# A change to a kernel

A Trainium2 kernel in Tile for eight cores. Each change is traced through the code before it is run; then its result is given, and at the end why.

## The inputs

From the reference program:

~~~python
D_MODEL = 1024
BATCH = 1
SEQ = 128
DEPTH = 2
DEC_BATCH = 1
DEC_SEQ = 512
PAST_LEN = 256
GRID_W = 64
HEAD_DIM = 64
N_Q_HEADS = 8
N_KV_HEADS = 2
GQA_GROUP = N_Q_HEADS // N_KV_HEADS
ATTN_WIDTH = N_Q_HEADS * HEAD_DIM
KV_WIDTH = N_KV_HEADS * HEAD_DIM
CONV_WIDTH = D_MODEL // 2
CONV_K = 3
POOL_WIDTH = D_MODEL // 2
POOL_WINDOWS = (2, 4, 8, 16)
POOL_GROUP = POOL_WIDTH // len(POOL_WINDOWS)
MIX_WIDTH = CONV_WIDTH + ATTN_WIDTH
EVEN_IN = 3 * CONV_WIDTH + ATTN_WIDTH + 2 * KV_WIDTH
ODD_IN = ATTN_WIDTH + 2 * KV_WIDTH + POOL_WIDTH
EVEN_SPLITS = (CONV_WIDTH, 2 * CONV_WIDTH, 3 * CONV_WIDTH, 3 * CONV_WIDTH + ATTN_WIDTH, 3 * CONV_WIDTH + ATTN_WIDTH + KV_WIDTH)
ODD_SPLITS = (ATTN_WIDTH, ATTN_WIDTH + KV_WIDTH, ATTN_WIDTH + 2 * KV_WIDTH)
Q_BLOCK = 128
WINDOW = 128
D_FF = 2816
N_EXPERTS = 8
TOP_K = 2
D_FF_EXPERT = 1024
ROPE_THETA = 10000.0
EPS = 1e-6
N_EVEN = (DEPTH + 1) // 2
N_ODD = DEPTH // 2
kernel_name = 'hybrid_flow_prefix_trunk'
~~~

The reference program's inputs, by name, type and shape, before any split over the cores:

~~~text
x_prompt: bfloat16 [1, 128, 1024]
x_sample: bfloat16 [1, 512, 1024]
cache_k: bfloat16 [1, 2, 2, 256, 64]
cache_v: bfloat16 [1, 2, 2, 256, 64]
c: bfloat16 [1, 1024]
c_ctx: bfloat16 [1024]
norm1: bfloat16 [2, 1024]
norm2: bfloat16 [2, 1024]
w_mod: bfloat16 [2, 1024, 6144]
b_mod: bfloat16 [2, 6144]
ev_w_in: bfloat16 [1, 1024, 2304]
ev_conv: bfloat16 [1, 3, 512]
ev_q_norm: bfloat16 [1, 64]
ev_k_norm: bfloat16 [1, 64]
ev_w_out: bfloat16 [1, 1024, 1024]
od_w_in: bfloat16 [1, 1024, 1280]
od_q_norm: bfloat16 [1, 64]
od_k_norm: bfloat16 [1, 64]
od_sink: bfloat16 [1, 8]
od_pool_w: bfloat16 [1, 4, 128, 128]
od_pool_scale: bfloat16 [1, 512]
od_w_out: bfloat16 [1, 1024, 1024]
ffn_w1: bfloat16 [1, 1024, 2816]
ffn_w3: bfloat16 [1, 1024, 2816]
ffn_w2: bfloat16 [1, 2816, 1024]
moe_router: bfloat16 [1, 1024, 8]
moe_router_b: bfloat16 [1, 8]
moe_w1: bfloat16 [1, 8, 1024, 1024]
moe_w3: bfloat16 [1, 8, 1024, 1024]
moe_w2: bfloat16 [1, 8, 1024, 1024]
~~~

## The kernel

This version passes the check below. Parts that the changes do not touch are left out, as marked.

~~~python
import numpy as np
import ml_dtypes
from concourse import mybir, bass
BF = mybir.dt.bfloat16
F32 = mybir.dt.float32
F16 = mybir.dt.float16
I32 = mybir.dt.int32
U32 = mybir.dt.uint32
AL = mybir.AluOpType
AF = mybir.ActivationFunctionType
AX = mybir.AxisListType
EPS = 1e-6
R8 = ("core_a", "core_b", "hbm")
NEG = -1e30
def input_shard_spec():
    return {
        "x_prompt": (None, None, R8),
        "x_sample": (None, None, R8),
        "cache_k": (None, None, "core_a", None, None),
        "cache_v": (None, None, "core_a", None, None),
        "norm1": (None, R8),
        "norm2": (None, R8),
# ... lines 23 to 35 left out
TAGS = {'zqk0': 'zqk', 'zqk1': 'zqk', 'zb0': 'zb', 'zb1': 'zb', 'zsq0': 'zsq', 'zsq1': 'zsq', 'rq0': 'rq', 'rq1': 'rq', 't10': 't1', 't11': 't1', 't20': 't2', 't21': 't2', 'qT0': 'qT', 'qT1': 'qT', 'dg0': 'dg', 'dg1': 'dg', 'pkv0': 'pkv', 'pkv1': 'pkv', 'pov0': 'pov', 'pov1': 'pov', 'pks0': 'pks', 'pks1': 'pks', 'pok0': 'pok', 'pok1': 'pok', 'rc0': 'rc', 'rc1': 'rc', 'tbkv0': 'tbkv', 'tbkv1': 'tbkv', 'rbca': 'b0', 'rbcb': 'b1', 'rbcc': 'b0', 'rbcd': 'b1', 'X0': 'xa', 'X2': 'xa', 'X1': 'xb', 'X3': 'xb', 'E00': 'e0', 'E01': 'e1', 'E02': 'e2', 'E03': 'e3', 'E10': 'e0', 'E11': 'e1', 'El0': 'e2', 'El1': 'e3', 'rbcf0': 'b1', 'rbcm0': 'b1', 'sq00': 'sq', 'sq01': 'sq', 'sq10': 'sq', 'sq11': 'sq'}
for _n in ('zqk0', 'zqk1', 'rq0', 'rq1', 'z1', 'z2', 'rc0', 'rc1', 'cvv', 'U', 't10', 't11', 't20', 't21', 'a32', 'fo'):
    TAGS[_n] = 'f'
for _i in range(3):
    TAGS[f'hf{_i}'] = f'hm{_i}'
for _i in range(4):
    TAGS[f'pay{_i}'] = 'pay'
TAGS['mp0'] = TAGS['mp1'] = TAGS['fb'] = 'mp'
TAGS['wo3'] = 'we3'
TAGS['wokv'] = 'wekv'
TAGS['gc'] = 'ga'
TAGS['zsq0'] = TAGS['zsq1'] = 'sq'
TAGS['dT'] = 'cgb'
TAGS['xd'] = 'bgb'
TAGS['tbv1'] = 'tbkv'
BUFS = {'f': 7, 'pay': 2}
def _constants():
    c = {}
    c["ident"] = np.eye(128)
    c["ones"] = np.ones((128, 128))
    blk = np.zeros((128, 128))
    blk[:64, :64] = 1.0 / 64
    blk[64:, 64:] = 1.0 / 64
    c["blk"] = blk
    rt = np.zeros((128, 128))
    for b in range(2):
        for a in range(2):
            for j in range(16):
                i0 = b * 64 + a * 32 + j
                i1 = i0 + 16
                rt[i1, i0] = -1.0
                rt[i0, i1] = 1.0
    c["rt"] = rt
    t = np.arange(512)
    inv = 10000.0 ** (-np.arange(16) / 16.0)
    pos = np.stack([t // 64, t % 64], 0)
    ang = np.zeros((64, 512))
    for a in range(2):
        for h in range(2):
            for j in range(16):
                ang[a * 32 + h * 16 + j] = pos[a] * inv[j]
    ang = np.concatenate([ang, ang], 0)
    c["cos"] = np.cos(ang)
    c["sin"] = np.sin(ang)
    i = np.arange(128)
    c["mprev"] = np.where(i[None, :] >= i[:, None], 0.0, NEG)
    c["mnext"] = np.where(i[None, :] <= i[:, None], 0.0, NEG)
    names = ["ident", "ones", "blk", "rt", "cos", "sin", "mprev", "mnext"]
    off, o = {}, 0
    for n in names:
        off[n] = (o, c[n].shape[1])
        o += c[n].shape[1]
    big = np.concatenate([c[n].astype(np.float16 if n in ("cos", "sin", "rt") else ml_dtypes.bfloat16).view(np.uint16) for n in names], 1)
    bands = np.zeros((4, 128, 11, 128))
    def band(n, w):
        m = np.zeros((n, n))
        for tt in range(n):
            lo = min(max(tt - w // 2, 0), n)
            hi = min(max(tt - w // 2 + w, 0), n)
            m[lo:hi, tt] = 1.0 / (hi - lo)
            m[tt, tt] -= 1.0
        return m
    blocks = []
    for tt in range(4):
        for ss in (tt - 1, tt, tt + 1):
            if 0 <= ss < 4:
                blocks.append((tt, ss))
    for g, w in enumerate((2, 4, 8, 16)):
        m = band(512, w)
        for bi, (tt, ss) in enumerate(blocks):
            bands[g, :, bi] = m[ss * 128:(ss + 1) * 128, tt * 128:(tt + 1) * 128]
        bands[g, :, 10] = band(128, w)
    bands = bands.astype(ml_dtypes.bfloat16)
    ids = np.tile(np.arange(8, dtype=np.float32)[:, None, None], (1, 128, 1))
    return big, off, bands, blocks, ids
def kernel(tc, ins, outs):
    nc = tc.nc
    V, S, T, P, Y = nc.vector, nc.scalar, nc.tensor, nc.gpsimd, nc.sync
    pid = nc.partition_id()
    G8 = [list(range(8))]
    big, off, bands, blocks, ids = _constants()
    big_d = nc.inline_tensor(big, name="cst_big")
    bands_d = nc.inline_tensor(bands, name="cst_bands")
    ids_d = nc.inline_tensor(ids, name="cst_ids")
    SEG = ((0, 512, 0), (512, 640, 1))
    with tc.sbuf_pool(name="sb", bufs=1) as sb, tc.psum_pool(name="ps", bufs=4) as psp:
        def tl(shape, dt, name):
            tag = TAGS.get(name, name)
            return sb.tile(list(shape), dt, name=name, tag=tag, bufs=BUFS.get(tag, 1))
        cnt = [0]
        def ps(dt=F32):
            cnt[0] += 1
            n = 1024 if dt == F32 else 2048
            return psp.tile([128, n], dt, tag="s2", name=f"ps{cnt[0]}")
# ... lines 130 to 143 left out
        SYNC = mybir.DependencyInfo(mybir.DependencyClass.Sync, mybir.DependencyReason.DATA)
        def ld(out, in_, eng=None):
            d = (eng or Y).dma_start(out=out, in_=in_)
            if gate[0] is not None:
                tc.add_manual_dep(d.ins, gate[0].ins.name, SYNC, reason="load after exchange")
            return d
# ... lines 150 to 152 left out
        wms = [sb.tile([128, 8, 6, 128], BF, tag="wm", name=f"wm{l}") for l in range(2)]
        def load_mod(l, a):
            ld(wms[l][:, :, a, :], ins["w_mod"][l].rearrange("(p k) (a c) -> p k a c", p=128, a=6)
               [:, :, a, bass.ds(pid * 128, 128)])
        load_mod(0, 1)
        load_mod(0, 0)
        cst = tl([128, big.shape[1]], mybir.dt.uint16, "cst")
        ld(cst[:, 0:512], big_d[:, 0:512], S)
        K = {n: cst[:, o:o + w].bitcast(F16 if n in ("cos", "sin", "rt") else BF) for n, (o, w) in off.items()}
# ... lines 162 to 176 left out
        wev = tl([128, 8, 64], BF, "wev")
# ... lines 178 to 182 left out
        gq = tl([128, 2], BF, "gq")
        ck = tl([128, 2, 2, 64], BF, "ck")
        cv = tl([128, 2, 2, 64], BF, "cv")
        cw = tl([64, 3], BF, "cw")
        kgb = tl([128, 2, 64], BF, "kgb")
        weo = tl([128, 8, 128], BF, "weo")
        wf = sb.tile([128, 8704], BF, tag="wbig", name="wf")
# ... lines 190 to 192 left out
        wo3 = tl([128, 8, 128], BF, "wo3")
        wot = tl([128, 8, 192], BF, "wot")
        wokv = tl([128, 8, 256], BF, "wokv")
        bnd = tl([128, 11, 128], BF, "bnd")
        poolw = tl([128, 64], BF, "poolw")
        psc = tl([64, 1], BF, "psc")
        snk = tl([128, 1], BF, "snk")
        woo = tl([128, 8, 128], BF, "woo")
        rw = tl([128, 8], BF, "rw")
        rb = tl([128, 8], BF, "rb")
        myid = tl([128, 1], F32, "myid")
        wx1 = tl([128, 8, 1024], BF, "wx1")
        wx3 = tl([128, 8, 1024], BF, "wx3")
        wx2 = sb.tile([128, 8, 1024], BF, tag="wbig", name="wx2")
        def load_pre():
            for l, (qn, kn) in enumerate((("ev_q_norm", "ev_k_norm"), ("od_q_norm", "od_k_norm"))):
                ld(gq[0:64, l:l + 1], ins[qn][0].unsqueeze(1), S)
                ld(gq[64:128, l:l + 1], ins[kn][0].unsqueeze(1), S)
            ld(cst[:, 512:], big_d[:, 512:], S)
            for l in range(2):
                ld(ck[:, l], ins["cache_k"][0, l, 0].rearrange("(j p) d -> p j d", p=128), S)
                ld(cv[:, l], ins["cache_v"][0, l, 0].rearrange("(j p) d -> p j d", p=128), S)
            ld(cw[:], ins["ev_conv"][0].rearrange("j c -> c j"), S)
        def load_g1():
            ld(we1[:, :, 0:64], evin[:, :, bass.ds(p64 + 512, 64)])
            ld(we2[:], evin[:, :, bass.ds(p64 + 1024, 64)])
            ld(we1[:, :, 64:128], evin[:, :, bass.ds(p64, 64)])
            eo = ins["ev_w_out"][0]
            ld(weo[0:64], eo[0:512, :].rearrange("(r p) c -> p r c", p=64))
            ld(weo[64:128], eo[512:1024, :].rearrange("(r p) c -> p r c", p=64))
            for a in range(2, 6):
                load_mod(0, a)
            ld(wekv[:], evin[:, :, 2048:2304])
            for l, kn in enumerate(("ev_k_norm", "od_k_norm")):
                ld(kgb[:, l], ins[kn][0].partition_broadcast(128))
            for k in range(0, 8, 4):
                ld(wf1[:, k:k + 4], ins["ffn_w1"][0].rearrange("(k p) c -> p k c", p=128)[:, k:k + 4])
                ld(wf3[:, k:k + 4], ins["ffn_w3"][0].rearrange("(k p) c -> p k c", p=128)[:, k:k + 4])
        def load_g2():
            ld(wf2[:, 0:2], ins["ffn_w2"][0, 0:256].rearrange("(k p) c -> p k c", p=128))
            ld(wf2[0:96, 2], ins["ffn_w2"][0, 256:352])
            for a in (1, 0, 2, 3, 4, 5):
                load_mod(1, a)
            ld(wo3[:, :, 0:64], odin[:, :, bass.ds(p64, 64)])
            ld(wo3[:, :, 64:128], odin[:, :, bass.ds(h64 + 512, 64)])
            ld(wot[:, :, 0:64], odin[:, :, bass.ds(h64 + 640, 64)])
            ld(wot[:, :, 64:192], odin[:, :, bass.ds((pid // 2) * 128 + 768, 128)])
            ld(bnd[:], bands_d[bass.ds(pid // 2, 1)].rearrange("o p b c -> p (o b) c"))
            ld(poolw[:], ins["od_pool_w"][0, 0])
            ld(psc[:], ins["od_pool_scale"][0].unsqueeze(1))
            ld(snk[:], ins["od_sink"][0].partition_broadcast(128))
            ld(rw[:], ins["moe_router"][0][bass.ds(pid * 128, 128), :])
            ld(rb[:], ins["moe_router_b"][0].partition_broadcast(128))
            ld(myid[:], ids_d[bass.ds(pid, 1)].rearrange("o p c -> p (o c)"))
        def load_g3():
            ld(wokv[:], odin[:, :, 512:768])
            oo = ins["od_w_out"][0]
            ld(woo[64:128], oo[0:512, :].rearrange("(r p) c -> p r c", p=64))
            ld(woo[0:64], oo[512:1024, :].rearrange("(r p) c -> p r c", p=64))
            for k in range(0, 8, 2):
                ld(wx1[:, k:k + 2], ins["moe_w1"][0, 0].rearrange("(k p) c -> p k c", p=128)[:, k:k + 2])
                ld(wx3[:, k:k + 2], ins["moe_w3"][0, 0].rearrange("(k p) c -> p k c", p=128)[:, k:k + 2])
            for k in range(0, 8, 2):
                ld(wx2[:, k:k + 2], ins["moe_w2"][0, 0].rearrange("(k p) c -> p k c", p=128)[:, k:k + 2])
        with tc.collective(replica_groups=G8, shared_outs=shared, sems=9) as cc:
            sems = list(cc.sems)
            def xchg(out, in_, i, **kw):
                inc = cc.remote_dma_broadcast_einops(out, in_, remote_sem=sems[i], **kw)
                cc.wait_inc(sems[i], inc, acquire=[out])
            cs = tl([128, 8, 2], BF, "cs")
            for i in range(2):
                S.activation(cs[:, :, i], cr[:, i], AF.Silu)
            pv = ps(BF)
            T.transpose(pv[:, 0:16], vr[:], ident[0:16, 0:16])
# ... lines 267 to 270 left out
            def do_mod(l, parts):
                pm = ps()
                for i, a in enumerate(parts):
                    for k in range(8):
                        T.matmul(pm[:, 2 * i:2 * i + 2], wms[l][:, k, a, :], cs[:, k, :], start=(k == 0), stop=(k == 7))
                a0, n = 6 * l + parts[0], len(parts)
                V.tensor_tensor(mod[:, a0:a0 + n, :], pm[:, 0:2 * n].rearrange("p (a c) -> p a c", c=2),
                                vt[:, a0:a0 + n].unsqueeze(2).to_broadcast([128, n, 2]), AL.add)
                for j, a in ((0, 1), (1, 4)):
                    if a in parts:
                        nn = vt[:, 12 + 2 * j + l:13 + 2 * j + l]
                        V.tensor_scalar(gsm[:, 2 * l + j, :], mod[:, 6 * l + a, :], 1.0, nn, AL.add, AL.mult)
            do_mod(0, [0, 1])
            X = [tl([128, 640], F32, f"X{i}") for i in range(4)]
            px = ps(BF)
            for t in range(5):
                T.transpose(px[:, t * 128:(t + 1) * 128], xt[:, t, :], ident)
            V.tensor_copy(X[0][:], px[:, 0:640])
            def gain_q(l):
                g = tl([128, 1], F32, f"gf{l}")
                V.tensor_copy(g[:], gq[:, l:l + 1])
                V.tensor_scalar_mul(g[0:64], g[0:64], 0.125)
                rtg = tl([128, 128], F16, f"rtg{l}")
                V.tensor_scalar_mul(rtg[:], K["rt"], g[:])
                cg = tl([128, 512], F16, f"cg{l}")
                V.tensor_scalar_mul(cg[:], K["cos"], g[:])
                return g, rtg, cg
            VT = [tl([128, 7, 65], F16, f"VT{l}") for l in range(2)]
            kT = [tl([65, 896], F16, f"kT{l}") for l in range(2)]
            gains = []
            cdg = tl([64, 3, 64], F16, "cdg")
            def setup_attn():
              gains.append(gain_q(0))
              gains.append(gain_q(1))
              cwf = tl([64, 3], F32, "cwf")
              P.tensor_copy(cwf[:], cw[:])
              for j in range(3):
                  P.tensor_scalar_mul(cdg[:, j], ident[0:64, 0:64], cwf[:, j:j + 1])
              for l in range(2):
                P.memset(VT[l][:, :, 64:65], 1.0)
                P.memset(kT[l][64:65, :], 1.0)
                P.tensor_copy(VT[l][:, 5:7, 0:64], cv[:, l])
                pk = ps(BF)
                for j in range(2):
                    T.transpose(pk[0:64, j * 128:(j + 1) * 128], ck[:, l, j, :], ident)
                V.tensor_copy(kT[l][0:64, 640:896], pk[0:64, 0:256])
            def make_A(xT, l, j, dst, si, pay):
                gs = gsm[:, 2 * l + j, :]
                sh = mod[:, 6 * l + 3 * j, :]
                for (a, b, c) in SEG:
                    S.activation(pay[:, a:b], xT[:, a:b], AF.Identity, scale=gs[:, c:c + 1])
                V.tensor_copy(pay[:, 640:642], sh)
                sq = tl([128, 640], BF, f"sq{l}{j}")
                V.tensor_tensor(sq[:], xT[:], xT[:], AL.mult)
                pq = ps()
                for t in range(5):
                    T.matmul(pq[:, t:t + 1], sq[:, t * 128:(t + 1) * 128], ones[:, 0:1], start=True, stop=True)
                V.tensor_copy(pay[:, 642:652].bitcast(F32), pq[:, 0:5])
                if j == 1 and l == 1:
                    a32 = tl([128, 640], F32, "a32")
                    for (a, b, c) in SEG:
                        V.tensor_scalar_mul(a32[:, a:b], xT[:, a:b], gs[:, c:c + 1])
                    rwf = tl([128, 8], F32, "rwf")
                    V.tensor_copy(rwf[:], rw[:])
                    pl = ps()
                    for t in range(5):
                        T.matmul(pl[:, t * 8:(t + 1) * 8], a32[:, t * 128:(t + 1) * 128], rwf[:], start=True, stop=True)
                    for c in range(2):
                        T.matmul(pl[:, 40 + 8 * c:48 + 8 * c], sh[:, c:c + 1].to_broadcast([128, 128]), rwf[:], start=True, stop=True)
                    V.tensor_copy(pay[:, 652:764].bitcast(F32), pl[:, 0:56])
                xchg(recv[dst].bitcast(mybir.dt.uint16), pay[:].bitcast(mybir.dt.uint16), si, repeat="R p f -> S p R f")
            def rsqrt(dst, x, n, name):
                y = tl([128, n], F32, "ny" + name)
                t_ = tl([128, n], F32, "nt" + name)
                V.tensor_scalar(y[:].bitcast(I32), x.bitcast(I32), -0.5, 1597463007.0, AL.mult, AL.add)
                for it in range(2):
                    V.tensor_tensor(t_[:], y[:], y[:], AL.mult)
                    V.scalar_tensor_tensor(t_[:], t_[:], -0.5, x, AL.mult, AL.mult)
                    V.scalar_tensor_tensor(dst if it == 1 else y[:], t_[:], 1.5, y[:], AL.add, AL.mult)
            def stats(g, name, n=5):
                st = tl([128, n], F32, "st" + name)
                gate[0] = V.tensor_reduce(st[:], g[:, :, 642:642 + 2 * n].bitcast(F32).rearrange("p r t -> p t r"), AX.X, AL.add)
                rs = tl([128, 5], F32, "rs" + name)
                x_ = tl([128, 5], F32, "sx" + name)
                V.tensor_scalar(x_[:], st[:, 0:5], 1.0 / 1024, EPS, AL.mult, AL.add)
                rsqrt(rs[:], x_[:], 5, name)
                r16 = tl([128, 5], F16, "rh" + name)
                V.tensor_copy(r16[:], rs[:])
                return st, rs, r16
            def bcast(r16, name):
                pr = ps()
                for t in range(5):
                    T.matmul(pr[:, t * 128:(t + 1) * 128], r16[:, t:t + 1].to_broadcast([128, 128]), ident, start=True, stop=True)
                rbc = tl([128, 640], F32, "rbc" + name)
                S.copy(rbc[:], pr[:, 0:640])
                return rbc
            def warm(src, n):
                p = ps()
                for i in range(n):
                    T.matmul(p[:, 0:512], src[:, 0:128], src[:, 0:512], start=True, stop=True)
            def proj(w, g, c0, m, nsh=2):
                p = ps()
                for k in range(8):
                    T.matmul(p[0:m, 0:512], w[:, k, c0:c0 + m], g[:, k, 0:512], start=(k == 0), stop=(k == 7))
                for k in range(8):
                    T.matmul(p[0:m, 512:640 + nsh], w[:, k, c0:c0 + m], g[:, k, 512:640 + nsh], start=(k == 0), stop=(k == 7))
                return p
            def biascol(p, m, name):
                b = tl([128, 2], F32, "bc" + name)
                S.copy(b[0:m], p[0:m, 640:642])
                return b
            def qk_prep(p, rbc, l):
                g, rtg, cg = gains[l]
                b = biascol(p, 128, f"qk{l}")
                z = tl([128, 640], F32, f"zqk{l}")
                V.tensor_tensor(z[:], p[:, 0:640], rbc[:], AL.mult)
                zb = tl([128, 640], F16, f"zb{l}")
                sq = tl([128, 640], BF, f"zsq{l}")
                for (a, bb, c) in SEG:
                    S.activation(sq[:, a:bb], z[:, a:bb], AF.Square, bias=b[:, c:c + 1])
                for (a, bb, c) in SEG:
                    S.activation(zb[:, a:bb], z[:, a:bb], AF.Identity, bias=b[:, c:c + 1])
                pn = ps()
                for t in range(5):
                    T.matmul(pn[:, 2 * t:2 * t + 2], sq[:, t * 128:(t + 1) * 128], blk[:, 0:65:64], start=True, stop=True)
                x_ = tl([128, 10], F32, f"qx{l}")
                V.tensor_scalar(x_[:], pn[:, 0:10], EPS, None, AL.add)
                r16 = tl([128, 5, 2], F16, f"qr{l}")
                rsqrt(r16[:].rearrange("p a b -> p (a b)"), x_[:], 10, f"q{l}")
                rq = ps()
                for t in range(5):
                    for hh in range(2):
                        T.matmul(rq[64 * hh:64 * hh + 64, t * 128:(t + 1) * 128], r16[:, t, hh:hh + 1].to_broadcast([128, 64]), ident, start=True, stop=True)
                prt = ps()
                T.matmul(prt[:, 0:512], rtg[:], zb[:, 0:512], start=True, stop=True)
                t1 = tl([128, 512], F32, f"t1{l}")
                P.tensor_tensor(t1[:], zb[:, 0:512], cg[:], AL.mult)
                t2 = tl([128, 512], F32, f"t2{l}")
                V.tensor_tensor(t2[:], prt[:, 0:512], K["sin"], AL.mult)
                V.tensor_tensor(t1[:], t1[:], t2[:], AL.add)
                qT = tl([65, 640], F16, f"qT{l}")
                V.tensor_tensor(kT[l][0:64, 0:512], t1[64:128], rq[64:128, 0:512], AL.mult)
                V.tensor_tensor(qT[0:64, 0:512], t1[0:64], rq[0:64, 0:512], AL.mult)
                V.scalar_tensor_tensor(kT[l][0:64, 512:640], zb[64:128, 512:640], g[64:128], rq[64:128, 512:640], AL.mult, AL.mult)
                V.scalar_tensor_tensor(qT[0:64, 512:640], zb[0:64, 512:640], g[0:64], rq[0:64, 512:640], AL.mult, AL.mult)
                return qT
            def tok_bias(g, w, n, name, conds=(0, 1)):
                p = ps()
                b = tl([128, len(conds), n], F32, "tb" + name)
                for i, c in enumerate(conds):
                    for k in range(8):
                        T.matmul(p[:, i * 512:i * 512 + n], g[:, k, 640 + c:641 + c].to_broadcast([128, 128]), w[:, k, :],
                                 start=(k == 0), stop=(k == 7))
                    S.copy(b[:, i], p[:, i * 512:i * 512 + n])
                return b
            def prompt_kv(g, wkv, rs, l):
                tb = tok_bias(g, wkv, 256, f"kv{l}", conds=(1,))
                p = ps()
                for k in range(8):
                    T.matmul(p[:, 0:256], g[:, k, 512:640], wkv[:, k, :], start=(k == 0), stop=(k == 7))
                z = tl([128, 256], F32, f"pkv{l}")
                V.scalar_tensor_tensor(z[:], p[:, 0:256], rs[:, 4:5], tb[:, 0], AL.mult, AL.add)
                ov = tl([128, 128], BF, f"pov{l}")
                V.tensor_copy(ov[:], z[:, 128:256])
                Y.dma_start(out=outs[3][0, l].rearrange("h t d -> t h d"), in_=ov[:].rearrange("p (h d) -> p h d", h=2))
                s2 = tl([128, 2, 64], F32, f"pks{l}")
                zk = z[:, 0:128].rearrange("p (h d) -> p h d", h=2)
                P.tensor_tensor(s2[:], zk, zk, AL.mult)
                r2 = tl([128, 2], F32, f"pkr{l}")
                V.tensor_reduce(r2[:], s2[:], AX.X, AL.add)
                V.tensor_scalar(r2[:], r2[:], 1.0 / 64, EPS, AL.mult, AL.add)
                r2b = tl([128, 2], F32, f"pkq{l}")
                rsqrt(r2b[:], r2[:], 2, f"p{l}")
                r2 = r2b
                ok = tl([128, 2, 64], BF, f"pok{l}")
                for h in range(2):
                    V.scalar_tensor_tensor(ok[:, h], z[:, h * 64:(h + 1) * 64], r2[:, h:h + 1], kgb[:, l], AL.mult, AL.mult)
                Y.dma_start(out=outs[2][0, l].rearrange("h t d -> t h d"), in_=ok[:])
            ACTE = AF.Exp
            def attn(l, qT, pay):
                k_ = kT[l]
                v_ = VT[l]
                odd = l == 1
                mxs = tl([128, 5], F16, f"mxs{l}")
                def qmax(qt):
                    p = ps()
                    lq = qT[0:64, qt * 128:(qt + 1) * 128]
                    if qt == 4:
                        n = 128
                        T.matmul(p[:, 0:128], lq, k_[0:64, 512:640], start=True, stop=True)
                    elif not odd:
                        n = 768
                        T.matmul(p[:, 0:512], lq, k_[0:64, 0:512], start=True, stop=True)
                        T.matmul(p[:, 512:768], lq, k_[0:64, 640:896], start=True, stop=True)
                    else:
                        n = 256
                        T.matmul(p[:, 0:256], lq, k_[0:64, 640:896], start=True, stop=True)
                        for kt in (qt - 1, qt, qt + 1):
                            if 0 <= kt < 4:
                                msk = {-1: "mprev", 0: None, 1: "mnext"}[kt - qt]
                                T.matmul(p[:, n:n + 128], lq, k_[0:64, kt * 128:(kt + 1) * 128], start=True, stop=msk is None)
                                if msk:
                                    T.matmul(p[:, n:n + 128], ident, K[msk], start=False, stop=True)
                                n += 128
                    V.tensor_reduce(mxs[:, qt:qt + 1], p[:, 0:n], AX.X, AL.max, negate=True)
                def qrow(a, b):
                    if odd:
                        V.tensor_scalar(mxs[:, a:b], mxs[:, a:b], nsk[:], None, AL.min)
                    p = ps()
                    for qt in range(a, b):
                        T.matmul(p[64:65, (qt - a) * 128:(qt - a + 1) * 128], mxs[:, qt:qt + 1], ident, start=True, stop=True)
                    S.copy(qT[64:65, a * 128:b * 128], p[64:65, 0:(b - a) * 128])
                ent = []
                def scores(keys, a, b, name):
                    w = (b - a) * 128
                    p = ps()
                    e = tl([128, len(keys) * w], F16, name)
                    for u, (kc, vs) in enumerate(keys):
                        T.matmul(p[:, u * w:(u + 1) * w], k_[:, kc:kc + 128], qT[:, a * 128:b * 128], start=True, stop=True)
                        ent.append((v_[:, vs, :], e, u * w, a, b - a))
                    n = len(keys) * w
                    S.activation(e[:, 0:n], p[:, 0:n], ACTE)
                loc = [(j * 128, j) for j in range(4)]
                ctx = [(640, 5), (768, 6)]
                qmax(0)
                qmax(1)
                qrow(0, 2)
                qmax(2)
                qmax(3)
                qmax(4)
                if not odd:
                    scores(loc, 0, 2, f"E{l}0")
                    scores(ctx, 0, 2, f"E{l}1")
                    qrow(2, 5)
                    scores(loc, 2, 4, f"E{l}2")
                    scores(ctx, 2, 4, f"E{l}3")
                else:
                    scores(ctx, 0, 2, f"E{l}0")
                    qrow(2, 5)
                    scores(ctx, 2, 4, f"E{l}1")
                    for kt in range(4):
# ... lines 512 to 514 left out
                        qs = slice(q0 * 128, q0 * 128 + w)
                        T.matmul(p[:, 0:w], k_[0:64, kt * 128:(kt + 1) * 128], qT[0:64, qs], start=True, stop=False)
                        for qt in range(q0, q1 + 1):
                            if qt != kt:
                                msk = "mnext" if qt == kt - 1 else "mprev"
                                T.matmul(p[:, (qt - q0) * 128:(qt - q0 + 1) * 128], K[msk], ident, start=False, stop=False)
                        T.matmul(p[:, 0:w], k_[64:65, 0:128], qT[64:65, qs], start=False, stop=True)
                        e = tl([128, 384], F16, f"El{kt}")
                        S.activation(e[:, 0:w], p[:, 0:w], ACTE)
                        ent.append((v_[:, kt, :], e, 0, q0, q1 - q0 + 1))
                scores([(512, 4)], 4, 5, f"Ep{l}")
                po = ps()
                for qt in range(5):
                    mine = [x for x in ent if x[3] <= qt < x[3] + x[4]]
                    for i, (vv, e, co, q0, nq) in enumerate(mine):
                        c0 = co + (qt - q0) * 128
                        T.matmul(po[:, qt * 65:(qt + 1) * 65], e[:, c0:c0 + 128], vv, start=(i == 0), stop=(i == len(mine) - 1))
                pov = po[:, 0:325].rearrange("p (t d) -> p t d", t=5)
                den = tl([128, 5], F32, f"den{l}")
                if odd:
                    V.tensor_scalar(den[:], mxs[:], snkf[:], None, AL.add)
                    S.activation(den[:], den[:], ACTE)
                    V.tensor_tensor(den[:], den[:], pov[:, :, 64], AL.add)
                    V.reciprocal(den[:], den[:])
                else:
                    V.reciprocal(den[:], pov[:, :, 64])
                oT = tl([128, 5, 64], BF, f"oT{l}")
                V.tensor_tensor(oT[:], pov[:, :, 0:64], den[:].unsqueeze(2).to_broadcast([128, 5, 64]), AL.mult)
                pt_ = ps(BF)
                for qt in range(5):
                    T.transpose(pt_[0:64, qt * 128:(qt + 1) * 128], oT[:, qt, :], ident)
                V.tensor_copy(pay[64:128, 0:640], pt_[0:64, 0:640])
            def out_proj(w, mx_, xo, xn, g1):
                p = ps()
                for r in range(8):
                    T.matmul(p[:, 0:512], w[:, r, :], mx_[:, r, 0:512], start=(r == 0), stop=(r == 7))
                for r in range(8):
                    T.matmul(p[:, 512:640], w[:, r, :], mx_[:, r, 512:640], start=(r == 0), stop=(r == 7))
                for (a, b, c) in SEG:
                    V.scalar_tensor_tensor(xn[:, a:b], p[:, a:b], g1[:, c:c + 1], xo[:, a:b], AL.mult, AL.add)
            pay0 = tl([128, 652], F16, "pay0")
            make_A(X[0], 0, 0, "ga", 0, pay0)
            load_pre()
            ga = recv["ga"]
            warm(pay0, 10)
            st, rs, r16 = stats(ga, "a")
            load_g1()
            setup_attn()
            p3 = proj(we3, ga, 0, 128)
            rbc = bcast(r16, "a")
            qT0 = qk_prep(p3, rbc, 0)
            tb = tok_bias(ga, wev, 64, "v0")
            pvv = ps()
            for t in range(5):
                for k in range(8):
                    T.matmul(pvv[:, t * 64:(t + 1) * 64], ga[:, k, t * 128:(t + 1) * 128], wev[:, k, :], start=(k == 0), stop=(k == 7))
            for t in range(5):
                V.scalar_tensor_tensor(VT[0][:, t, 0:64], pvv[:, t * 64:(t + 1) * 64], rs[:, t:t + 1], tb[:, int(t == 4)], AL.mult, AL.add)
            mp0 = tl([128, 640], BF, "mp0")
            p1 = proj(we1, ga, 0, 128)
            b1 = biascol(p1, 128, "c1")
            z1 = tl([128, 640], F32, "z1")
            V.tensor_tensor(z1[:], p1[:, 0:640], rbc[:], AL.mult)
            p2 = proj(we2, ga, 0, 64)
            b2 = biascol(p2, 64, "c2")
            z2 = tl([64, 640], F32, "z2")
            V.tensor_tensor(z2[:], p2[0:64, 0:640], rbc[0:64], AL.mult)
            cgb = tl([64, 640], BF, "cgb")
            bgb = tl([64, 640], BF, "bgb")
            for (a, b, c) in SEG:
                S.activation(cgb[:, a:b], z1[0:64, a:b], AF.Identity, bias=b1[0:64, c:c + 1])
                S.activation(bgb[:, a:b], z1[64:128, a:b], AF.Identity, bias=b1[64:128, c:c + 1])
            U = tl([64, 644], F16, "U")
            P.memset(U[:], 0.0)
            for (a, b, c) in SEG:
                V.scalar_tensor_tensor(U[:, a + 1 + 2 * c:b + 1 + 2 * c], z2[:, a:b], b2[0:64, c:c + 1], cgb[:, a:b], AL.add, AL.mult)
            pc = ps()
            for (a, b, c) in SEG:
                for j in range(3):
                    T.matmul(pc[0:64, a:b], cdg[:, j], U[:, a + 2 * c + j:b + 2 * c + j], start=(j == 0), stop=(j == 2))
            V.tensor_tensor(mp0[0:64, :], pc[0:64, 0:640], bgb[:], AL.mult)
            attn(0, qT0, mp0)
            xchg(recv["mx"], mp0[:], 1, repeat="R p f -> S p R f")
            do_mod(0, [2, 3, 4, 5])
            rs_a = rs
            out_proj(weo, recv["mx"], X[0], X[1], mod[:, 2, :])
            pay1 = tl([128, 652], F16, "pay1")
            make_A(X[1], 0, 1, "gb", 2, pay1)
            gb = recv["gb"]
            prompt_kv(ga, wekv, rs_a, 0)
            st, rs, r16 = stats(gb, "b")
            load_g2()
            rb_ = [None]
            def gated(g, wA, wB, c0, m, rbc, hid, name):
                pa = proj(wA, g, c0, m)
                if rbc[0] is None:
                    rbc[0] = bcast(r16, name)
                rbc = rbc[0]
                ba = biascol(pa, m, "a" + name)
                za = sb.tile([128, 640], F32, tag="f", name="za" + name, bufs=7)
                V.tensor_tensor(za[0:m], pa[0:m, 0:640], rbc[0:m], AL.mult)
                for (a, b, c) in SEG:
                    S.activation(za[0:m, a:b], za[0:m, a:b], AF.Silu, bias=ba[0:m, c:c + 1])
                pb = proj(wB, g, c0, m)
                bb_ = biascol(pb, m, "b" + name)
                zb_ = sb.tile([128, 640], F32, tag="f", name="zbb" + name, bufs=7)
                V.tensor_tensor(zb_[0:m], pb[0:m, 0:640], rbc[0:m], AL.mult)
                for (a, b, c) in SEG:
                    V.scalar_tensor_tensor(hid[0:m, a:b], zb_[0:m, a:b], bb_[0:m, c:c + 1], za[0:m, a:b], AL.add, AL.mult)
            hf = [tl([128, 640], BF, f"hf{i}") for i in range(3)]
            ms = (128, 128, 96)
            for i in range(3):
                gated(gb, wf1, wf3, 128 * i, ms[i], rb_, hf[i], f"f{i}")
            snd = rxC[:].rearrange("p (s f) -> p s f", s=8)
            for s in range(8):
                p = ps()
                for (a, b) in ((0, 512), (512, 640)):
                    for kt in range(3):
                        T.matmul(p[:, a:b], wf2[0:ms[kt], kt, s * 128:(s + 1) * 128], hf[kt][0:ms[kt], a:b], start=(kt == 0), stop=(kt == 2))
                if s % 2:
                    S.copy(snd[:, s], p[:, 0:640])
                else:
                    V.tensor_copy(snd[:, s], p[:, 0:640])
            xchg(recv["fr"], snd, 3, rearrange="R p S f -> S p R f")
            do_mod(1, [0, 1, 2, 3, 4, 5])
            def rsum(r):
                p = ps()
                for (a, b) in ((0, 512), (512, 640)):
                    for k in range(8):
                        T.matmul(p[:, a:b], ident, r[:, k, a:b], start=(k == 0), stop=(k == 7))
                return p
            p = rsum(recv["fr"])
            for (a, b, c) in SEG:
                V.scalar_tensor_tensor(X[2][:, a:b], p[:, a:b], mod[:, 5, c:c + 1], X[1][:, a:b], AL.mult, AL.add)
            snkf = tl([128, 1], F32, "snkf")
            V.tensor_copy(snkf[:], snk[:])
            nsk = tl([128, 1], F32, "nsk")
            V.tensor_scalar(nsk[:], snk[:], -1.0, None, AL.mult)
            pscf = tl([64, 1], F32, "pscf")
            V.tensor_copy(pscf[:], psc[:])
            pay2 = tl([128, 652], F16, "pay2")
            make_A(X[2], 1, 0, "gc", 4, pay2)
            gc_ = recv["gc"]
            warm(pay2, 10)
            st, rs, r16 = stats(gc_, "c")
            load_g3()
            p3 = proj(wo3, gc_, 0, 128)
            rbc = bcast(r16, "c")
            qT1 = qk_prep(p3, rbc, 1)
            tb = tok_bias(gc_, wot, 192, "v1")
            xd = tl([128, 5, 128], BF, "xd")
            for t in range(5):
                pt = ps()
                for k in range(8):
                    T.matmul(pt[:, 0:192], gc_[:, k, t * 128:(t + 1) * 128], wot[:, k, :], start=(k == 0), stop=(k == 7))
                V.scalar_tensor_tensor(VT[1][:, t, 0:64], pt[:, 0:64], rs[:, t:t + 1], tb[:, int(t == 4), 0:64], AL.mult, AL.add)
                V.scalar_tensor_tensor(xd[:, t], pt[:, 64:192], rs[:, t:t + 1], tb[:, int(t == 4), 64:192], AL.mult, AL.add)
            pd = ps()
            for bi, (tt, ss) in enumerate(blocks):
                fs = [b_[1] for b_ in blocks if b_[0] == tt]
                T.matmul(pd[:, tt * 128:(tt + 1) * 128], xd[:, ss, :], bnd[:, bi, :], start=(ss == fs[0]), stop=(ss == fs[-1]))
            T.matmul(pd[:, 512:640], xd[:, 4, :], bnd[:, 10, :], start=True, stop=True)
            dT = tl([128, 640], BF, "dT")
            S.copy(dT[:], pd[:, 0:640])
            py = ps()
            T.matmul(py[0:64, 0:512], poolw[:], dT[:, 0:512], start=True, stop=True)
            T.matmul(py[0:64, 512:640], poolw[:], dT[:, 512:640], start=True, stop=True)
            mp1 = tl([128, 640], BF, "mp1")
            S.activation(mp1[0:64, :], py[0:64, 0:640], AF.Copy, scale=pscf[:])
            attn(1, qT1, mp1)
            xchg(recv["mo"], mp1[:], 5, repeat="R p f -> S p R f")
            rs_c = rs
            out_proj(woo, recv["mo"], X[2], X[3], mod[:, 8, :])
            pay3 = tl([128, 764], F16, "pay3")
            make_A(X[3], 1, 1, "gd", 6, pay3)
            gd = recv["gd"]
            prompt_kv(gc_, wokv, rs_c, 1)
            st, rs, r16 = stats(gd, "d", 61)
            rb_ = [None]
            lg = tl([128, 5, 8], F32, "lg")
            rbf = tl([128, 2, 8], F32, "rbf")
            V.tensor_tensor(rbf[:], st[:, 45:61].rearrange("p (c e) -> p c e", c=2), rb[:].unsqueeze(1).to_broadcast([128, 2, 8]), AL.add)
            m8 = tl([128, 5, 8], F32, "m8")
            i8 = tl([128, 5, 8], U32, "i8")
            for t in range(5):
                V.scalar_tensor_tensor(lg[:, t], st[:, 5 + 8 * t:13 + 8 * t], rs[:, t:t + 1], rbf[:, int(t == 4)], AL.mult, AL.add)
                V.max(m8[:, t], lg[:, t])
                V.max_index(i8[:, t], m8[:, t], lg[:, t])
# ... lines 703 to 706 left out
            ex = tl([128, 5], F32, "ex")
            S.activation(ex[:], gd2[:], AF.Exp)
            g1v = tl([128, 5], F32, "g1v")
            V.tensor_scalar(g1v[:], ex[:], 1.0, None, AL.add)
            V.reciprocal(g1v[:], g1v[:])
            V.tensor_tensor(ex[:], ex[:], g1v[:], AL.mult)
# ... lines 713 to 732 left out
            hmt = sb.tile([128, 8, 640], BF, tag="wm", name="hmt")
# ... lines 734 to 756 left out
~~~

## The check

Each version is built for the chip and then run in the instruction-level simulator with its race detector on. The run must end, and the outputs must be finite and agree with the reference within bounds. A version can fail by a data race, a semaphore race, a deadlock, NaN or inf, wrong values, a read of memory that it has not written, or a refusal by the build. The simulator fills memory that was never written with NaN and refuses most reads of bytes that still belong to an earlier tile. Tile gives a tile its slot at its first write; tiles of one tag take their slots in the order in which the code first writes them, while other ready work may be reordered; a deadlock over slots is found when the kernel is built.

## Change 1, to the kernel above

~~~diff
--- before.py
+++ after.py
@@ -48,6 +48,7 @@
 TAGS['dT'] = 'cgb'
 TAGS['xd'] = 'bgb'
 TAGS['tbv1'] = 'tbkv'
+TAGS['vt0'] = TAGS['vt1'] = 'vtm'
 BUFS = {'f': 7, 'pay': 2}
 def _constants():
     c = {}
@@ -205,14 +206,14 @@
         wx3 = tl([128, 8, 1024], BF, "wx3")
         wx2 = sb.tile([128, 8, 1024], BF, tag="wbig", name="wx2")
         def load_pre():
+            ld(cst[:, 512:], big_d[:, 512:])
+            for l in range(2):
+                ld(ck[:, l], ins["cache_k"][0, l, 0].rearrange("(j p) d -> p j d", p=128))
+                ld(cv[:, l], ins["cache_v"][0, l, 0].rearrange("(j p) d -> p j d", p=128))
             for l, (qn, kn) in enumerate((("ev_q_norm", "ev_k_norm"), ("od_q_norm", "od_k_norm"))):
-                ld(gq[0:64, l:l + 1], ins[qn][0].unsqueeze(1), S)
-                ld(gq[64:128, l:l + 1], ins[kn][0].unsqueeze(1), S)
-            ld(cst[:, 512:], big_d[:, 512:], S)
-            for l in range(2):
-                ld(ck[:, l], ins["cache_k"][0, l, 0].rearrange("(j p) d -> p j d", p=128), S)
-                ld(cv[:, l], ins["cache_v"][0, l, 0].rearrange("(j p) d -> p j d", p=128), S)
-            ld(cw[:], ins["ev_conv"][0].rearrange("j c -> c j"), S)
+                ld(gq[0:64, l:l + 1], ins[qn][0].unsqueeze(1))
+                ld(gq[64:128, l:l + 1], ins[kn][0].unsqueeze(1))
+            ld(cw[:], ins["ev_conv"][0].rearrange("j c -> c j"))
         def load_g1():
             ld(we1[:, :, 0:64], evin[:, :, bass.ds(p64 + 512, 64)])
             ld(we2[:], evin[:, :, bass.ds(p64 + 1024, 64)])
@@ -254,6 +255,7 @@
                 ld(wx3[:, k:k + 2], ins["moe_w3"][0, 0].rearrange("(k p) c -> p k c", p=128)[:, k:k + 2])
             for k in range(0, 8, 2):
                 ld(wx2[:, k:k + 2], ins["moe_w2"][0, 0].rearrange("(k p) c -> p k c", p=128)[:, k:k + 2])
+        load_pre()
         with tc.collective(replica_groups=G8, shared_outs=shared, sems=9) as cc:
             sems = list(cc.sems)
             def xchg(out, in_, i, **kw):
@@ -280,6 +282,8 @@
                     if a in parts:
                         nn = vt[:, 12 + 2 * j + l:13 + 2 * j + l]
                         V.tensor_scalar(gsm[:, 2 * l + j, :], mod[:, 6 * l + a, :], 1.0, nn, AL.add, AL.mult)
+            dmy = tl([128, 1], F32, "dmy")
+            S.activation(dmy[:], cs[:, 0, 0:1], AF.Exp)
             do_mod(0, [0, 1])
             X = [tl([128, 640], F32, f"X{i}") for i in range(4)]
             px = ps(BF)
@@ -379,8 +383,7 @@
                 b = tl([128, 2], F32, "bc" + name)
                 S.copy(b[0:m], p[0:m, 640:642])
                 return b
-            def qk_prep(p, rbc, l):
-                g, rtg, cg = gains[l]
+            def qk_a(p, rbc, l):
                 b = biascol(p, 128, f"qk{l}")
                 z = tl([128, 640], F32, f"zqk{l}")
                 V.tensor_tensor(z[:], p[:, 0:640], rbc[:], AL.mult)
@@ -390,6 +393,9 @@
                     S.activation(sq[:, a:bb], z[:, a:bb], AF.Square, bias=b[:, c:c + 1])
                 for (a, bb, c) in SEG:
                     S.activation(zb[:, a:bb], z[:, a:bb], AF.Identity, bias=b[:, c:c + 1])
+                return zb, sq
+            def qk_b(zb, sq, l):
+                g, rtg, cg = gains[l]
                 pn = ps()
                 for t in range(5):
                     T.matmul(pn[:, 2 * t:2 * t + 2], sq[:, t * 128:(t + 1) * 128], blk[:, 0:65:64], start=True, stop=True)
@@ -397,14 +403,17 @@
                 V.tensor_scalar(x_[:], pn[:, 0:10], EPS, None, AL.add)
                 r16 = tl([128, 5, 2], F16, f"qr{l}")
                 rsqrt(r16[:].rearrange("p a b -> p (a b)"), x_[:], 10, f"q{l}")
+                prt = ps()
+                T.matmul(prt[:, 0:512], rtg[:], zb[:, 0:512], start=True, stop=True)
+                t1 = tl([128, 512], F32, f"t1{l}")
+                P.tensor_tensor(t1[:], zb[:, 0:512], cg[:], AL.mult)
+                return r16, prt, t1
+            def qk_c(zb, r16, prt, t1, l):
+                g, rtg, cg = gains[l]
                 rq = ps()
                 for t in range(5):
                     for hh in range(2):
                         T.matmul(rq[64 * hh:64 * hh + 64, t * 128:(t + 1) * 128], r16[:, t, hh:hh + 1].to_broadcast([128, 64]), ident, start=True, stop=True)
-                prt = ps()
-                T.matmul(prt[:, 0:512], rtg[:], zb[:, 0:512], start=True, stop=True)
-                t1 = tl([128, 512], F32, f"t1{l}")
-                P.tensor_tensor(t1[:], zb[:, 0:512], cg[:], AL.mult)
                 t2 = tl([128, 512], F32, f"t2{l}")
                 V.tensor_tensor(t2[:], prt[:, 0:512], K["sin"], AL.mult)
                 V.tensor_tensor(t1[:], t1[:], t2[:], AL.add)
@@ -447,7 +456,7 @@
                     V.scalar_tensor_tensor(ok[:, h], z[:, h * 64:(h + 1) * 64], r2[:, h:h + 1], kgb[:, l], AL.mult, AL.mult)
                 Y.dma_start(out=outs[2][0, l].rearrange("h t d -> t h d"), in_=ok[:])
             ACTE = AF.Exp
-            def attn(l, qT, pay):
+            def attn(l, qT, pay, mid, late):
                 k_ = kT[l]
                 v_ = VT[l]
                 odd = l == 1
@@ -498,6 +507,7 @@
                 qmax(2)
                 qmax(3)
                 qmax(4)
+                mid()
                 if not odd:
                     scores(loc, 0, 2, f"E{l}0")
                     scores(ctx, 0, 2, f"E{l}1")
@@ -523,6 +533,7 @@
                         S.activation(e[:, 0:w], p[:, 0:w], ACTE)
                         ent.append((v_[:, kt, :], e, 0, q0, q1 - q0 + 1))
                 scores([(512, 4)], 4, 5, f"Ep{l}")
+                late()
                 po = ps()
                 for qt in range(5):
                     mine = [x for x in ent if x[3] <= qt < x[3] + x[4]]
@@ -554,7 +565,6 @@
                     V.scalar_tensor_tensor(xn[:, a:b], p[:, a:b], g1[:, c:c + 1], xo[:, a:b], AL.mult, AL.add)
             pay0 = tl([128, 652], F16, "pay0")
             make_A(X[0], 0, 0, "ga", 0, pay0)
-            load_pre()
             ga = recv["ga"]
             warm(pay0, 10)
             st, rs, r16 = stats(ga, "a")
@@ -562,46 +572,60 @@
             setup_attn()
             p3 = proj(we3, ga, 0, 128)
             rbc = bcast(r16, "a")
-            qT0 = qk_prep(p3, rbc, 0)
-            tb = tok_bias(ga, wev, 64, "v0")
-            pvv = ps()
-            for t in range(5):
-                for k in range(8):
-                    T.matmul(pvv[:, t * 64:(t + 1) * 64], ga[:, k, t * 128:(t + 1) * 128], wev[:, k, :], start=(k == 0), stop=(k == 7))
-            for t in range(5):
-                V.scalar_tensor_tensor(VT[0][:, t, 0:64], pvv[:, t * 64:(t + 1) * 64], rs[:, t:t + 1], tb[:, int(t == 4)], AL.mult, AL.add)
-            mp0 = tl([128, 640], BF, "mp0")
+            zb, sq = qk_a(p3, rbc, 0)
             p1 = proj(we1, ga, 0, 128)
             b1 = biascol(p1, 128, "c1")
             z1 = tl([128, 640], F32, "z1")
             V.tensor_tensor(z1[:], p1[:, 0:640], rbc[:], AL.mult)
+            r16q, prt, t1 = qk_b(zb, sq, 0)
+            cgb = tl([64, 640], BF, "cgb")
+            bgb = tl([64, 640], BF, "bgb")
+            pvv = ps()
+            def vmm(t):
+                for k in range(8):
+                    T.matmul(pvv[:, t * 64:(t + 1) * 64], ga[:, k, t * 128:(t + 1) * 128], wev[:, k, :], start=(k == 0), stop=(k == 7))
+            for t in range(4):
+                vmm(t)
+            qT0 = qk_c(zb, r16q, prt, t1, 0)
+            vmm(4)
+            vtmp = tl([128, 5, 192], F16, "vt0")
+            for t in range(5):
+                S.activation(vtmp[:, t, 0:64], pvv[:, t * 64:(t + 1) * 64], AF.Copy, scale=rs[:, t:t + 1])
+            for (a, b, c) in SEG:
+                S.activation(cgb[:, a:b], z1[0:64, a:b], AF.Identity, bias=b1[0:64, c:c + 1])
+            for (a, b, c) in SEG:
+                S.activation(bgb[:, a:b], z1[64:128, a:b], AF.Identity, bias=b1[64:128, c:c + 1])
+            tb = tok_bias(ga, wev, 64, "v0")
+            P.tensor_tensor(VT[0][:, 0:4, 0:64], vtmp[:, 0:4, 0:64], tb[:, 0:1].to_broadcast([128, 4, 64]), AL.add)
+            P.tensor_tensor(VT[0][:, 4, 0:64], vtmp[:, 4, 0:64], tb[:, 1], AL.add)
             p2 = proj(we2, ga, 0, 64)
             b2 = biascol(p2, 64, "c2")
-            z2 = tl([64, 640], F32, "z2")
-            V.tensor_tensor(z2[:], p2[0:64, 0:640], rbc[0:64], AL.mult)
-            cgb = tl([64, 640], BF, "cgb")
-            bgb = tl([64, 640], BF, "bgb")
-            for (a, b, c) in SEG:
-                S.activation(cgb[:, a:b], z1[0:64, a:b], AF.Identity, bias=b1[0:64, c:c + 1])
-                S.activation(bgb[:, a:b], z1[64:128, a:b], AF.Identity, bias=b1[64:128, c:c + 1])
+            mp0 = tl([128, 640], BF, "mp0")
             U = tl([64, 644], F16, "U")
-            P.memset(U[:], 0.0)
-            for (a, b, c) in SEG:
-                V.scalar_tensor_tensor(U[:, a + 1 + 2 * c:b + 1 + 2 * c], z2[:, a:b], b2[0:64, c:c + 1], cgb[:, a:b], AL.add, AL.mult)
-            pc = ps()
-            for (a, b, c) in SEG:
-                for j in range(3):
-                    T.matmul(pc[0:64, a:b], cdg[:, j], U[:, a + 2 * c + j:b + 2 * c + j], start=(j == 0), stop=(j == 2))
-            V.tensor_tensor(mp0[0:64, :], pc[0:64, 0:640], bgb[:], AL.mult)
-            attn(0, qT0, mp0)
+            for a in (0, 513, 643):
+                P.memset(U[:, a:a + (2 if a == 513 else 1)], 0.0)
+            def mid0():
+                z2 = tl([64, 640], F32, "z2")
+                V.tensor_tensor(z2[:], p2[0:64, 0:640], rbc[0:64], AL.mult)
+                for (a, b, c) in SEG:
+                    V.scalar_tensor_tensor(U[:, a + 1 + 2 * c:b + 1 + 2 * c], z2[:, a:b], b2[0:64, c:c + 1], cgb[:, a:b], AL.add, AL.mult)
+            def late0():
+                pc = ps()
+                for (a, b, c) in SEG:
+                    for j in range(3):
+                        T.matmul(pc[0:64, a:b], cdg[:, j], U[:, a + 2 * c + j:b + 2 * c + j], start=(j == 0), stop=(j == 2))
+                V.tensor_tensor(mp0[0:64, :], pc[0:64, 0:640], bgb[:], AL.mult)
+            attn(0, qT0, mp0, mid0, late0)
             xchg(recv["mx"], mp0[:], 1, repeat="R p f -> S p R f")
             do_mod(0, [2, 3, 4, 5])
+            warm(mp0, 10)
             rs_a = rs
             out_proj(weo, recv["mx"], X[0], X[1], mod[:, 2, :])
             pay1 = tl([128, 652], F16, "pay1")
             make_A(X[1], 0, 1, "gb", 2, pay1)
             gb = recv["gb"]
             prompt_kv(ga, wekv, rs_a, 0)
+            warm(pay1, 6)
             st, rs, r16 = stats(gb, "b")
             load_g2()
             rb_ = [None]
@@ -637,6 +661,7 @@
                     V.tensor_copy(snd[:, s], p[:, 0:640])
             xchg(recv["fr"], snd, 3, rearrange="R p S f -> S p R f")
             do_mod(1, [0, 1, 2, 3, 4, 5])
+            warm(hf[2], 12)
             def rsum(r):
                 p = ps()
                 for (a, b) in ((0, 512), (512, 640)):
@@ -660,35 +685,49 @@
             load_g3()
             p3 = proj(wo3, gc_, 0, 128)
             rbc = bcast(r16, "c")
-            qT1 = qk_prep(p3, rbc, 1)
-            tb = tok_bias(gc_, wot, 192, "v1")
+            zb, sq = qk_a(p3, rbc, 1)
+            vtmp = tl([128, 5, 192], F16, "vt1")
             xd = tl([128, 5, 128], BF, "xd")
-            for t in range(5):
+            def tmm(t):
                 pt = ps()
                 for k in range(8):
                     T.matmul(pt[:, 0:192], gc_[:, k, t * 128:(t + 1) * 128], wot[:, k, :], start=(k == 0), stop=(k == 7))
-                V.scalar_tensor_tensor(VT[1][:, t, 0:64], pt[:, 0:64], rs[:, t:t + 1], tb[:, int(t == 4), 0:64], AL.mult, AL.add)
-                V.scalar_tensor_tensor(xd[:, t], pt[:, 64:192], rs[:, t:t + 1], tb[:, int(t == 4), 64:192], AL.mult, AL.add)
-            pd = ps()
-            for bi, (tt, ss) in enumerate(blocks):
-                fs = [b_[1] for b_ in blocks if b_[0] == tt]
-                T.matmul(pd[:, tt * 128:(tt + 1) * 128], xd[:, ss, :], bnd[:, bi, :], start=(ss == fs[0]), stop=(ss == fs[-1]))
-            T.matmul(pd[:, 512:640], xd[:, 4, :], bnd[:, 10, :], start=True, stop=True)
+                S.activation(vtmp[:, t], pt[:, 0:192], AF.Copy, scale=rs[:, t:t + 1])
+            for t in range(3):
+                tmm(t)
+            r16q, prt, t1 = qk_b(zb, sq, 1)
+            for t in range(3, 5):
+                tmm(t)
+            qT1 = qk_c(zb, r16q, prt, t1, 1)
+            tb = tok_bias(gc_, wot, 192, "v1")
+            for o, ap in ((slice(64, 192), xd[:]), (slice(0, 64), VT[1][:, 0:5, 0:64])):
+                n = o.stop - o.start
+                P.tensor_tensor(ap[:, 0:4], vtmp[:, 0:4, o], tb[:, 0:1, o].to_broadcast([128, 4, n]), AL.add)
+                P.tensor_tensor(ap[:, 4], vtmp[:, 4, o], tb[:, 1, o], AL.add)
+            mp1 = tl([128, 640], BF, "mp1")
             dT = tl([128, 640], BF, "dT")
-            S.copy(dT[:], pd[:, 0:640])
-            py = ps()
-            T.matmul(py[0:64, 0:512], poolw[:], dT[:, 0:512], start=True, stop=True)
-            T.matmul(py[0:64, 512:640], poolw[:], dT[:, 512:640], start=True, stop=True)
-            mp1 = tl([128, 640], BF, "mp1")
-            S.activation(mp1[0:64, :], py[0:64, 0:640], AF.Copy, scale=pscf[:])
-            attn(1, qT1, mp1)
+            def mid1():
+                pd = ps()
+                for bi, (tt, ss) in enumerate(blocks):
+                    fs = [b_[1] for b_ in blocks if b_[0] == tt]
+                    T.matmul(pd[:, tt * 128:(tt + 1) * 128], xd[:, ss, :], bnd[:, bi, :], start=(ss == fs[0]), stop=(ss == fs[-1]))
+                T.matmul(pd[:, 512:640], xd[:, 4, :], bnd[:, 10, :], start=True, stop=True)
+                V.tensor_copy(dT[:], pd[:, 0:640])
+            def late1():
+                py = ps()
+                T.matmul(py[0:64, 0:512], poolw[:], dT[:, 0:512], start=True, stop=True)
+                T.matmul(py[0:64, 512:640], poolw[:], dT[:, 512:640], start=True, stop=True)
+                S.activation(mp1[0:64, :], py[0:64, 0:640], AF.Copy, scale=pscf[:])
+            attn(1, qT1, mp1, mid1, late1)
             xchg(recv["mo"], mp1[:], 5, repeat="R p f -> S p R f")
             rs_c = rs
+            warm(mp1, 10)
             out_proj(woo, recv["mo"], X[2], X[3], mod[:, 8, :])
             pay3 = tl([128, 764], F16, "pay3")
             make_A(X[3], 1, 1, "gd", 6, pay3)
             gd = recv["gd"]
             prompt_kv(gc_, wokv, rs_c, 1)
+            warm(pay3, 6)
             st, rs, r16 = stats(gd, "d", 61)
             rb_ = [None]
             lg = tl([128, 5, 8], F32, "lg")
~~~

### Trace

1. Hunks in order.
 - TAGS: `vt0`, `vt1` share a new tag `vtm`, one slot.
 - `load_pre`: loads reordered and moved from queue S to Y; it is now called before the collective opens.
 - `dmy`: a [128,1] tile and an Exp on `cs`.
 - `qk_prep` split into `qk_a`, `qk_b`, `qk_c`; `prt` and `t1` now precede `rq`.
 - `attn` gains `mid` (after `qmax(4)`) and `late` (before `po`).
 - Layer 0: V values go PSUM to `vtmp` on S, then add on P; `U` is zeroed only at its edge columns; z2/U in `mid0`, convolution in `late0`.
 - New `warm` calls on `mp0`, `pay1`, `hf[2]`, `mp1`, `pay3`.
 - Layer 1: `tmm`, `vtmp`, P adds to `xd` and `VT[1]`, `mid1`, `late1`.

2. `load_pre`. Do the loads still have their tiles, and does the gate change? `gq`, `ck`, `cv`, `cw` and `cst` are all created above the new call. The old call stood before `stats(ga, "a")`, the first printed place that sets `gate[0]`, so the new one, earlier still, gains no dependency there. The bytes written are the same. Readers (`setup_attn`, `blk`, `K`) come later in the code, so Tile's tracked writes precede them. This closes.

3. `dmy`. `cs[:, 0, 0:1]` is written by the first of the two Silu activations (`cs[:, :, i]`, i = 0) a few lines above. The output is never read. Closed.

4. The `qk` split. `qk_a` writes `zb` and `sq` (tag `sq`). Before `qk_b` reads `sq`, does another tile of tag `sq` start? Between them layer 0 has `proj(we1)`, `biascol` and `z1`; layer 1 has three `tmm`. None writes that tag; the next `make_A` comes after attention. `gains[l]` is filled by `setup_attn`, called earlier. `t1` is made on P from SBUF operands `zb` and `cg`, legal for GpSimd.

5. PSUM slots. Each `ps()` tile is 1024 fp32, 4 KiB, two banks; four slots fill the 16 KiB. Layer 0: `p1` ends with `z1`; `pn` ends with `x_`; `prt` stays to `t2`; `pvv` stays to the `vtmp` copies; `rq` is the third live tile. After `qk_c`, `prt` and `rq` end; `pvv` ends; `tok_bias` takes one; `p2` stays until `z2` in `mid0`. Do `qmax(0..4)` and `qrow` starve behind it? The tiles come from a free pool, each `qmax` tile ends at its reduce, and `p2` occupies one of four. `z2`'s multiply depends on `p2` and `rbc`, not on a later PSUM tile. Layer 1: `prt` stays across `tmm(3)` and `tmm(4)`, again one slot, with room for `pt` and `rq`. No cycle shows.

6. `pvv` accumulation: five groups at columns 64t..64t+63, all in the first bank. Each group runs k = 0..7 without another group between, including `vmm(4)` after `qk_c`, whose matmuls go to other tiles. A new `start` clears bits but not data, as the Trainium skill's PSUM page states, so finished groups keep their values.

7. `U` edges. Memsets cover columns 0, 513–514 and 643. The writes: c = 0 gives 1..512, c = 1 gives 515..642. Together 0..643, all 644 columns. The taps: c = 0 reads from 0 (j = 0) to 513 (j = 2); c = 1 reads from 514 to 643. Every tap is written, and the zeros are at the segment edges.

8. `vtmp`. Layer 0 writes `[:, t, 0:64]` for t = 0..4 and reads only 0:64. Layer 1 writes all 192 columns for each t and reads 64:192 and 0:64. The P adds read SBUF only (`vtmp`, `tb`), so GpSimd touches no PSUM. Token 4 uses `tb[:, 1]`, the others `tb[:, 0:1]`, the same choice as `int(t == 4)`. The extra rounding to fp16 is small. `vtm` costs 1920 bytes per partition; the total cannot be formed from the printed lines.

9. Tags shared across layers. `xd` reuses `bgb`, whose last read is in `late0`; `dT` reuses `cgb`, last read in `mid0`. Both are first written in layer 1, later in code order. In tag `f`, layer 0 has, up to the end of `attn`, zqk0, z1, t10, t20, U, z2: six of seven slots.

10. `mid1`/`late1`: `dT` is written in full from `pd` (0..511 by `blocks`, 512..639 by the last matmul) on V; `late1` reads all of it and writes `mp1[0:64]`. The middle of `attn` is partly left out, but both callbacks and the `scores` calls are printed.

11. `warm` reads `src[:, 0:128]` as weights and `src[:, 0:512]` as the moving operand, over all 128 partitions. Are they written? `mp0`: `late0` writes rows 0–63, `attn` writes `pay[64:128, 0:640]`; complete. `mp1`: the same, rows 0–63 by `late1`. `pay1`, `pay3`: columns 0..639 on all 128 rows by `make_A`.

12. `warm(hf[2], 12)`. `hf` is `[tl([128, 640], BF, f"hf{i}") for i in range(3)]`. The writer is `gated(..., 128 * i, ms[i], ...)` with `ms = (128, 128, 96)`, ending in `hid[0:m, a:b]`. For i = 0 and 1, m = 128. For i = 2, m = 96: rows 0..95 are written in columns 0..639, and rows 96..127 are not.

13. Does any line fill rows 96..127 of `hf2`? The tile is created just above the loop, no memset stands there, and the only other use before the call is `hf[kt][0:ms[kt], a:b]`, a read limited to 96 rows. Tag `hm2` has one slot, so under this name nobody writes those bytes before `warm`. An earlier holder of the bytes would make it a refused read; otherwise they hold the NaN fill.

14. The first of the 12 matmuls reads `hf[2][:, 0:128]` and `hf[2][:, 0:512]` with K = 128, so 32 unwritten rows enter both operands. The product is discarded, so no output value need change, but the read itself occurs on every core and every schedule.

15. Weighing: steps 2–11 leave no fault. Step 12's read of rows 96–127 of `hf2` is certain. The forecast is a failure by a read of unwritten memory at `warm(hf[2], 12)`; NaN on the way is the other name the same fault could take.

Verdict before the run: it reads memory that it has not written, or goes out of bounds (chance of passing: 5 in 100).

### Result

The version read memory that it had not written, or went out of bounds.

~~~text
concourse.bass_interp.WorkerFailure: Worker process crashed during simulation: 1 (exit code 1), 2 (exit code 1), 3 (exit code 1), 4 (exit code 1), 5 (exit code 1), 6 (exit code 1), 7 (exit code 1), 8 (exit code 1)
Worker 1 raised RuntimeError: Attempt to read data for sbuf tensor hf2_779 (id: 120) accessed memory that's partially uninitialized
(The other workers' errors are in this exception's `raised`, and on stderr.)
~~~

## Trying a fix

Steps 12 to 14 found this fault. The message names `hf2_779`, the tile `hf[2]`: `ms[2]` is 96, so rows 96 to 127 stay unwritten while `warm(hf[2], 12)` reads all 128. The source must be a fully written tile; `hf[1]`, with `ms[1]` 128, is one of the same age.

~~~diff
--- before.py
+++ after.py
@@ -662,5 +662,5 @@
             xchg(recv["fr"], snd, 3, rearrange="R p S f -> S p R f")
             do_mod(1, [0, 1, 2, 3, 4, 5])
-            warm(hf[2], 12)
+            warm(hf[1], 12)
             def rsum(r):
                 p = ps()
~~~

`gated` writes `hf[1]` on 128 rows and columns 0 to 639, so both operands of the 12 matmuls are written. Shape and dtype stay, and no tile or byte is added. Tag `hm1` is held until these matmuls end; a later tile of that tag merely waits for them. The first fault may have hidden one in layer 1, such as a race, though the build went through. The trace found none there, so a pass is likely. Chance of passing: 86 in 100.

The patched version passed the check.

The run confirms that no unwritten row is read now and that no fault hidden behind it fails the check; the patched version was not run on a chip. The patch cures the fault and gives up only the warm-up's tie to `hf[2]`. "The source must be a fully written tile" is too strong: operands cut to rows 0 to 95 of `hf[2]` would do, as would a fill of its last rows.

## Why change 1 failed

The deciding rule is the check's own: the simulator fills memory that was never written with NaN and refuses to read it as an operand of a matmul like those in `warm`, whether or not the product is used.

Before the change, the reader of this tile before the exchange limited itself with `hf[kt][0:ms[kt], a:b]`, in step with the writer's `hid[0:m, a:b]`. The new call takes its span from `src` and knows nothing of `ms`.

On a chip, likely nothing would be harmed (not run): `p` inside `warm` is never read, and later matmuls into that PSUM slot open with `start=True`, which the Trainium skill's PSUM page says overwrites. The operands would only be stale bytes. The checker objects.

The trace in hindsight. Steps 12 and 13 decided the case and hold, and step 14 rightly noted that the product is discarded. Step 2 has one slip that changes nothing: it lists `blk` among the readers of what `load_pre` writes, but by the order in `_constants` `blk` lies in columns 256 to 383 of `cst`, which the earlier `ld(cst[:, 0:512], big_d[:, 0:512], S)` fills.

The result settles the doubt left in steps 13 and 15: the message says "uninitialized", not another tile's bytes and not NaN. Step 10 rested partly on left-out `attn` lines, and step 2 on `gate`, whose creation is not printed. The patched version keeps the other changed lines of steps 2 to 11 and passed, so none of those accesses fails the check.

To carry over. When a call that reads a tile over a fixed span is added (a warm-up matmul over 128 partitions), compare the partitions and columns it reads with what the tile's writers cover, especially the last tile of a split such as `(128, 128, 96)`.
